# A change to a kernel

A Trainium2 kernel in raw Bass for eight cores. Each change is traced through the code before it is run; then its result is given, and at the end why.

## The inputs

From the reference program:

~~~python
D_MODEL = 1024
BATCH = 8
SEQ = 2048
DEPTH = 2
W_POOL = D_MODEL // 2
W_SSM = D_MODEL // 2
W_LRU = D_MODEL // 2
W_GMLP = D_MODEL // 2
N_BRANCH = 4
W_BRANCH = D_MODEL // 2
POOL_WINDOWS = (2, 4, 8, 16)
POOL_GROUPS = 4
POOL_GC = W_POOL // POOL_GROUPS
SSM_H = 16
SSM_G = W_SSM // SSM_H
SSM_P = 64
SSM_DT_MIN = 1e-3
SSM_DT_MAX = 1e-1
LRU_BLOCKS = 8
LRU_BC = W_LRU // LRU_BLOCKS
LRU_C = 8.0
CONV_W = 4
GMLP_CHUNK = 128
GMLP_GROUPS = 4
GMLP_GC = W_GMLP // GMLP_GROUPS
D_FF = 4 * D_MODEL
D_IN = W_POOL + W_SSM + 2 * W_LRU + 2 * W_GMLP
SPLITS = (W_POOL, W_POOL + W_SSM, W_POOL + W_SSM + W_LRU, W_POOL + W_SSM + 2 * W_LRU)
EPS = 1e-6
def setup_inputs(seed: int = 0) -> dict:
    key = jax.random.key(seed)
    it = iter(jax.random.split(key, 48))
    nk = lambda: next(it)
    f32 = jnp.float32
    def nrm(shape, scale):
        return jax.random.normal(nk(), shape, f32) * scale
    def gain(shape):
        return 1.0 + 0.05 * jax.random.normal(nk(), shape, f32)
    Dp = DEPTH
    n_idx = jnp.arange(SSM_P, dtype=f32)
    lam_re = -0.5 + 0.01 * jax.random.normal(nk(), (Dp, 2, SSM_G, SSM_P), f32)
    lam_im = jnp.pi * n_idx + 0.01 * jax.random.normal(nk(), (Dp, 2, SSM_G, SSM_P), f32)
    log_dt = jax.random.uniform(nk(), (Dp, 2, SSM_G), f32, np.log(SSM_DT_MIN), np.log(SSM_DT_MAX))
    a0 = jax.random.uniform(nk(), (Dp, 2, W_LRU), f32, 0.9, 0.999)
    s0 = a0 ** (1.0 / LRU_C)
    lru_lam = jnp.log(s0) - jnp.log1p(-s0)
    return {
        'x': nrm((BATCH, SEQ, D_MODEL), 1.0),
        'c': nrm((BATCH, D_MODEL), 1.0),
        'ada_w': nrm((Dp, D_MODEL, 6 * D_MODEL), 0.5 * D_MODEL ** -0.5),
        'ada_b': nrm((Dp, 6 * D_MODEL), 0.02),
        'norm1_g': gain((Dp, D_MODEL)),
        'w_in': nrm((Dp, D_MODEL, D_IN), D_MODEL ** -0.5),
        'pool_w': nrm((Dp, POOL_GROUPS, POOL_GC, POOL_GC), POOL_GC ** -0.5),
        'pool_scale': gain((Dp, W_POOL)),
        'ssm_lam_re': lam_re,
        'ssm_lam_im': lam_im,
        'ssm_log_dt': log_dt,
        'ssm_b_re': nrm((Dp, SSM_G, SSM_P, SSM_H), (2 * SSM_H) ** -0.5),
        'ssm_b_im': nrm((Dp, SSM_G, SSM_P, SSM_H), (2 * SSM_H) ** -0.5),
        'ssm_c_re': nrm((Dp, 2, SSM_G, SSM_H, SSM_P), (2 * SSM_P) ** -0.5),
        'ssm_c_im': nrm((Dp, 2, SSM_G, SSM_H, SSM_P), (2 * SSM_P) ** -0.5),
        'ssm_d': nrm((Dp, W_SSM), 0.5),
        'ssm_glu_w': nrm((Dp, W_SSM, W_SSM), W_SSM ** -0.5),
        'ssm_glu_b': nrm((Dp, W_SSM), 0.02),
        'lru_conv_w': nrm((Dp, CONV_W, W_LRU), CONV_W ** -0.5),
        'lru_conv_b': nrm((Dp, W_LRU), 0.02),
        'lru_wa': nrm((Dp, 2, LRU_BLOCKS, LRU_BC, LRU_BC), LRU_BC ** -0.5),
        'lru_ba': nrm((Dp, 2, W_LRU), 0.02),
        'lru_wx': nrm((Dp, 2, LRU_BLOCKS, LRU_BC, LRU_BC), LRU_BC ** -0.5),
        'lru_bx': nrm((Dp, 2, W_LRU), 0.02),
        'lru_lam': lru_lam,
        'gmlp_norm_g': gain((Dp, W_GMLP)),
        'gmlp_ws': nrm((Dp, GMLP_GROUPS, GMLP_CHUNK, GMLP_CHUNK), 0.5 * GMLP_CHUNK ** -0.5),
        'gmlp_bs': gain((Dp, GMLP_GROUPS, GMLP_CHUNK)),
        'w_branch': nrm((Dp, N_BRANCH, W_BRANCH, D_MODEL), W_BRANCH ** -0.5),
        'w_gate': nrm((Dp, D_MODEL, N_BRANCH * D_MODEL), D_MODEL ** -0.5),
        'b_gate': nrm((Dp, N_BRANCH * D_MODEL), 0.02),
        'w_out': nrm((Dp, D_MODEL, D_MODEL), D_MODEL ** -0.5),
        'norm2_g': gain((Dp, D_MODEL)),
        'w_ff1': nrm((Dp, D_MODEL, D_FF), D_MODEL ** -0.5),
        'w_ff2': nrm((Dp, D_FF, D_MODEL), D_FF ** -0.5),
        'final_g': gain((D_MODEL,)),
    }
~~~

## The kernel

This version passes the check below. Parts that the changes do not touch are left out, as marked.

~~~python
import itertools
import numpy as np
from contextlib import ExitStack
import concourse.bass as bass
import concourse.mybir as mybir
from concourse.bass_utils import run_bass_kernel_spmd
F32 = mybir.dt.float32
BF16 = mybir.dt.bfloat16
I32 = mybir.dt.int32
AF = mybir.ActivationFunctionType
ALU = mybir.AluOpType
L = 2048
D = 1024
DEPTH = 2
# ... lines 15 to 23 left out
        self.sem = stack.enter_context(nc.semaphore(name))
# ... lines 25 to 29 left out
    def mark(self, *event):
        self.count += self.step
        self.counted[(self.name,) + event] = self.count
        return self.step
# ... lines 34 to 39 left out
    def wait_ge(self, flag, *event):
        value = flag.at(*event)
        if value > self.passed.get(flag.name, 0):
            self.e.wait_ge(flag.sem, value)
            self.passed[flag.name] = value
# ... lines 45 to 51 left out
    def f32(self, cols):
        a = self.ap[:, self.top:self.top + cols]
        self.top += cols
        self.peak = max(self.peak, self.top)
        assert self.top <= self.words, f"arena overflow {self.top} > {self.words}"
        return a
# ... lines 58 to 63 left out
def weights_in(nc):
    dram_in = lambda name, shape: nc.dram_tensor(name, list(shape), F32, kind="ExternalInput").ap()
    x_d = dram_in("x", [L, D])
    cb_d = dram_in("cb", [8, 128])
    pm_d = dram_in("pm", [128, 20 * 128])
    Wd = []
    for l in range(DEPTH):
        Wd.append(dict(
# ... lines 72 to 75 left out
            ssc=dram_in(f"ssc{l}", [128, 3 * 64]),
# ... lines 77 to 94 left out
def plan_sbuf(A):
    B = Bufs()
    B.ident = A.f32(128)
    B.onesb = A.bf16(128)
    B.pcol = [A.f32(PVROWS) for _ in range(DEPTH)]
    B.modt = [A.f32(48) for _ in range(DEPTH)]
    B.modA = [A.f32(16) for _ in range(DEPTH)]
    B.cond = A.f32(8)
    B.epsc = A.f32(1)
    B.halfpi = A.f32(1)
    B.onec = A.f32(1)
    B.magicc = A.f32(1)
    B.signs = A.f32(2)
    B.quarter = A.f32(1)
    B.turnsc = A.f32(2)
    B.ident3 = A.bf16(192)
    h_top = A.top
    B.hT = A.bf16(8 * L).rearrange("p (c t) -> p c t", c=8)
    x_top = A.top
    B.xT = A.f32(8 * L).rearrange("p (c t) -> p c t", c=8)
    top = A.top
    fixed = top + 16384
    def rms_bufs(R):
        R.rt = A.f32(512)
# ... lines 119 to 125 stand in the diff
    B.cbt = A.f32(128)
    B.xtok = [A.f32(D) for _ in range(3)]
    assert A.top <= fixed
    A.top = front
    B.zt = A.bf16(4 * L).rearrange("p (c i k) -> p c i k", c=4, i=8)
    B.s_rms = Bufs()
    rms_bufs(B.s_rms)
    A.top = fixed - 2048
    B.wss = A.bf16(8 * 512).rearrange("p (k n) -> p k n", k=8)
    A.top = fixed
    B.prm = A.f32(1664)
    B.pr, B.pi = [B.prm[:, i * 576:(i + 1) * 576].rearrange("p (n t) -> p n t", n=64) for i in range(2)]
    B.fre, B.fim, B.phi8, B.rho8 = [B.prm[:, 1152 + i * 64:1216 + i * 64] for i in range(4)]
    B.iot = B.prm[:, 1408:1664]
    B.ssb = A.f32(256).rearrange("p (v g h) -> p v g h", v=2, g=8)
    B.scc = A.f32(512).rearrange("p (v d g h) -> p v d g h", v=2, d=2, g=8)
    B.c1b = A.bf16(256).rearrange("p (d g h) -> p d g h", d=2, g=8)
    B.ssd = A.f32(32)
    B.dm = A.f32(128).rearrange("p (g h) -> p g h", g=8)
    B.bb = [A.f32(256).rearrange("p (d g h) -> p d g h", d=2, g=8) for _ in range(2)]
    B.bx = A.bf16(16 * 240).rearrange("p (d g m) -> p d g m", d=2, g=8)
    scr = A.top
    B.tv = [A.f32(1024) for _ in range(2)]
    B.BTo = A.bf16(16 * 192).rearrange("p (n m) -> p n m", n=16)
    B.Cst = [A.bf16(16 * 128).rearrange("p (n m) -> p n m", n=16) for _ in range(2)]
    B.kst = [A.bf16(128).rearrange("p (g h) -> p g h", g=8) for _ in range(2)]
    prep_end = A.top
    B.angs = [B.BTo.rearrange("p n m -> p (n m)")[:, i * 1024:(i + 1) * 1024] for i in range(2)]
    A.top = scr
    B.ssc = A.f32(192).rearrange("p (i n) -> p i n", i=3)
    B.par = [A.f32(64) for _ in range(6)]
    B.pw = [A.f32(576).rearrange("p (n t) -> p n t", n=64) for _ in range(4)]
    B.iot_i = A.f32(256)
    assert A.top <= prep_end
    A.top = prep_end
    A.top = fixed
    B.wgm = A.bf16(8 * 1024).rearrange("p (k n) -> p k n", k=8)
    B.wpo = A.bf16(8 * 512).rearrange("p (k n) -> p k n", k=8)
    B.pmb = A.bf16(20 * 128).rearrange("p (g v t) -> p g v t", g=4, v=5)
    B.pwb = A.bf16(4 * 128).rearrange("p (g d) -> p g d", g=4)
    B.gng = A.f32(512)
    B.gws = A.bf16(4 * 128).rearrange("p (g q) -> p g q", g=4)
    B.gbs = A.bf16(512)
    mix2 = A.top
    A.top = x_top
    B.U = [A.bf16(8 * 256).rearrange("p (g k) -> p g k", g=8) for _ in range(2)]
    B.BT = [A.bf16(16 * 192).rearrange("p (n m) -> p n m", n=16) for _ in range(2)]
    B.Ca = [A.bf16(16 * 128).rearrange("p (n m) -> p n m", n=16) for _ in range(2)]
    B.Cb = [A.bf16(16 * 128).rearrange("p (n m) -> p n m", n=16) for _ in range(2)]
    B.Ml = A.bf16(32 * 128).rearrange("p (g m) -> p g m", g=32)
    B.rho = A.f32(64)
    B.cosT = [A.bf16(1024) for _ in range(2)]
    B.sinT = [A.bf16(1024) for _ in range(2)]
    B.xa = [A.bf16(1024) for _ in range(2)]
    B.xs = [A.bf16(1024) for _ in range(2)]
    B.yast = [A.bf16(512), A.bf16(512)]
    assert A.top <= top, (A.top, top)
    A.top = top
    B.G = [A.bf16(1024).rearrange("p (g k) -> p g k", g=4) for _ in range(2)]
    B.Pp = [[A.bf16(4 * 258).rearrange("p (g k) -> p g k", g=4) for _ in range(2)] for _ in range(2)]
    B.guT = A.bf16(4 * L).rearrange("p (c t) -> p c t", c=4)
    B.gv = A.f32(8 * 512).rearrange("p (n c) -> p n c", n=8)
    B.utok = A.bf16(16 * 512).rearrange("p (n c) -> p n c", n=16)
    B.vn = [A.bf16(512), A.bf16(512)]
    assert A.top <= fixed, (A.top, fixed)
    A.top = mix2
    B.ygt = [A.bf16(1024).rearrange("p (g k) -> p g k", g=4) for _ in range(2)]
    B.pooled = [A.bf16(512) for _ in range(2)]
    B.gsq = A.f32(512)
    B.ssq = A.f32(16)
    B.ydst = [A.bf16(512).rearrange("p (g q) -> p g q", g=4) for _ in range(2)]
    A.top = x_top
    B.ygT = A.bf16(4 * L).rearrange("p (c i k) -> p c i k", c=4, i=8)
    B.wgl = A.bf16(4 * 512).rearrange("p (k n) -> p k n", k=4)
    B.sg = [A.f32(512), A.f32(512)]
    B.ybst = [A.bf16(L) for _ in range(2)]
    B.macc = B.xT
    A.top = top
    B.zrp = A.f32(L + 4)
    B.xc = A.f32(L)
    B.xcb = A.bf16(L)
    B.rr, B.ii, B.a2, B.hsum = [A.f32(L) for _ in range(4)]
    B.ycst = A.bf16(L)
    B.cl, B.cl2, B.lt1, B.lt2 = A.f32(8), A.f32(8), A.f32(8), A.f32(8)
    B.yk = A.bf16(4 * L).rearrange("p (c t) -> p c t", c=4)
    B.sgt = [A.f32(512), A.f32(512)]
    B.mtmp = [A.f32(512), A.f32(512)]
    B.wgb = [A.bf16(8 * 128).rearrange("p (k n) -> p k n", k=8) for _ in range(3)]
    B.wbb = [A.bf16(4 * 128).rearrange("p (k n) -> p k n", k=4) for _ in range(3)]
    B.wlr = [A.bf16(8 * 256).rearrange("p (k n) -> p k n", k=8) for _ in range(2)]
    B.lbd = A.bf16(16 * 128).rearrange("p (i c) -> p i c", i=16)
    A.top = top
    B.mrg = A.bf16(8 * L).rearrange("p (c t) -> p c t", c=8)
    B.xin = [A.f32(L) for _ in range(2)]
    B.wob = [A.bf16(8 * 128).rearrange("p (k n) -> p k n", k=8) for _ in range(2)]
    A.top = h_top
    B.h2 = A.bf16(8 * 1024).rearrange("p (c t) -> p c t", c=8)
    B.w1b = [A.bf16(8 * 512).rearrange("p (k n) -> p k n", k=8) for _ in range(2)]
    A.top = top
    B.w2b = [A.bf16(16 * 128).rearrange("p (k n) -> p k n", k=16) for _ in range(3)]
    B.f1 = A.bf16(16 * 1024).rearrange("p (c t) -> p c t", c=16)
    B.fsq = [A.f32(512), A.f32(512)]
    A.top += 512
    B.f_rms = Bufs()
    rms_bufs(B.f_rms)
    assert A.top == fixed
    A.top = top
    B.osq = A.bf16(8 * 512).rearrange("p (c t) -> p c t", c=8)
    B.ort = A.f32(512)
    B.yn = A.f32(8 * 512).rearrange("p (c t) -> p c t", c=8)
    B.otok = [A.f32(D), A.f32(D)]
    return B
def emit_program(table):
    nc = bass.Bass("TRN2", target_bir_lowering=False)
    x_d, cb_d, pm_d, Wd = weights_in(nc)
# ... lines 241 to 245 left out
    prm_d = nc.dram_tensor("prmscr", [DEPTH, 128, 1664], F32, kind="Internal").ap()
    bt_d = nc.dram_tensor("btscr", [DEPTH, 4, 128, 3072], BF16, kind="Internal").ap()
    c_d = nc.dram_tensor("cscr", [DEPTH, 4, 2, 128, 2048], BF16, kind="Internal").ap()
    k_d = nc.dram_tensor("kscr", [DEPTH, 32, 16, 15, 16], BF16, kind="Internal").ap()
    ang_d = nc.dram_tensor("angscr", [DEPTH, 16, 128, 1024], BF16, kind="Internal").ap()
    counted = {}
    with ExitStack() as st:
        AW = 53000
        arena_t = st.enter_context(nc.sbuf_tensor("arena", [128, AW], F32))
        A = Arena(arena_t[:], AW)
        banks = [st.enter_context(nc.psum_tensor(f"ps{i}", [128, 512], F32))[:] for i in range(8)]
        block = st.enter_context(nc.Block())
        B = plan_sbuf(A)
        flag = lambda name, step=1: Flag(nc, st, name, table, counted, step)
        joined = {e: flag("join_" + e) for e in ("pe", "act", "dve", "pool", "sp")}
# ... lines 261 to 263 left out
        pv_tr = flag("pv_tr")
        pcol_ok = flag("pcol_ok")
# ... lines 266 to 278 stand in the diff
        r_xn = flag("r_xn")
        h_ok = flag("h_ok")
# ... lines 281 to 288 left out
        sc_in = flag("sc_in", 16)
# ... lines 290 to 292 left out
        prm_out = flag("prm_out", 16)
# ... lines 294 to 297 left out
        a_pw = flag("a_pw")
# ... lines 299 to 302 left out
        a_c = flag("a_c")
        a_km = flag("a_km")
        a_k = flag("a_k")
        a_tx = flag("a_tx")
        a_ta = flag("a_ta")
        a_fr = flag("a_fr")
# ... lines 309 to 311 left out
        k_out = flag("k_out", 16)
# ... lines 313 to 360 left out
        def join(P, who, stage):
            P.e.drain().then_inc(joined[who].sem, joined[who].mark(stage))
            for other in joined:
# ... lines 364 to 370 stand in the diff
            if k < 8:
                return [("gu", (k - 4) * 4 + j) for j in range(4)] + [("sv", 2 * (k - 5) + j) for j in range(2) if k > 4]
# ... lines 373 to 380 left out
        def pe_rms(P, l, which, tt, R):
# ... lines 382 to 384 left out
            for c in range(8):
                mm = P.e.matmul(banks[0], lhsT=B.onesb, rhs=R.sq[:, c, :], start=c == 0, stop=c == 7)
# ... lines 387 to 405 stand in the diff
            for i in range(2 * (s - 3), 2 * (s - 2)) if 3 <= s <= 6 else []:
                P.wait_ge(a_bx, l, q)
                if i >= 2:
                    P.wait_ge(a_bt, l, q, i - 2)
                elif q > 0:
                    P.wait_ge(a_k, l, q - 1) if i == 0 else P.wait_ge(a_bt, l, q - 1, 7)
                elif l > 0:
                    P.wait_ge(joined["dve"], ("merge", 0))
                for h in range(2):
                    d, g = (i * 2 + h) // 8, (i * 2 + h) % 8
                    blk0 = 0 if d == 0 else 7
                    mm = pe.matmul(pb[i % 2][:, h * 192:(h + 1) * 192], lhsT=B.bx[:, d, g, blk0 * 16:blk0 * 16 + 128], rhs=B.ident3, start=True, stop=True)
                mm.then_inc(a_btm.sem, a_btm.mark(l, q, i))
            if s == 6:
                P.wait_ge(a_c1, l, q)
                P.wait_ge(a_bt, l, q, 6)
                for g in range(8):
                    pe.matmul(pb[0][:, g * 32:g * 32 + 16], lhsT=B.bx[:, 0, g, 0:128], rhs=B.c1b[:, 0, g, :], start=True, stop=False)
                    pe.matmul(pb[0][:, g * 32:g * 32 + 16], lhsT=B.bx[:, 1, g, 0:128], rhs=B.c1b[:, 1, g, :], start=False, stop=True)
                    mm = pe.matmul(pb[0][0:112, g * 32 + 16:g * 32 + 32], lhsT=B.bx[:, 1, g, 128:240], rhs=B.c1b[:, 1, g, :], start=True, stop=True)
                mm.then_inc(a_km.sem, a_km.mark(l, q))
        def pe_front(P, l):
            pe = P.e
            def zs_tile(tt):
                P.wait_ge(w_in, l, "wss")
                P.wait_ge(h_ok, l, 0, tt)
                for j in range(4):
                    i = tt * 4 + j
                    if i >= 3:
                        P.wait_ge(p_act if i % 2 == 1 else p_dve, l, "zs", i - 3)
# ... lines 436 to 453 stand in the diff
                    pe_state(P, l, k)
                if k >= 3 and k % 2 == 1:
# ... lines 456 to 460 left out
        def pe_fill(P, l, kind, n):
# ... lines 462 to 466 left out
            if kind == "utok":
                P.wait_ge(w_po, l)
                for kc in range(8):
                    mm = pe.matmul(bank, lhsT=B.hT[:, kc, n * 128:(n + 1) * 128], rhs=B.wpo[:, kc, :], start=kc == 0, stop=kc == 7)
            elif kind == "gv":
                P.wait_ge(w_gm, l)
                for kc in range(8):
                    mm = pe.matmul(bank, lhsT=B.hT[:, kc, n * 128:(n + 1) * 128], rhs=B.wgm[:, kc, 512:1024], start=kc == 0, stop=kc == 7)
            elif kind == "gu":
                P.wait_ge(w_gm, l)
                j, tt = n % 4, n // 4
                for kc in range(8):
                    mm = pe.matmul(bank, lhsT=B.wgm[:, kc, j * 128:(j + 1) * 128], rhs=B.hT[:, kc, tt * 512:(tt + 1) * 512], start=kc == 0, stop=kc == 7)
            elif kind == "sv":
# ... lines 481 to 483 left out
                for g in range(4):
                    pe.matmul(bank[:, g * 128:(g + 1) * 128], lhsT=B.vn[n % 2][:, g * 128:(g + 1) * 128], rhs=B.gws[:, g, :], start=True, stop=False)
                    mm = pe.matmul(bank[:, g * 128:(g + 1) * 128], lhsT=B.onesb[0:1, :], rhs=B.gbs[0:1, g * 128:(g + 1) * 128], start=False, stop=True)
            elif kind == "po":
# ... lines 488 to 490 left out
                for n4 in range(4):
                    nt = tt * 4 + n4
                    srcs = [ns for ns in (nt - 1, nt, nt + 1) if 0 <= ns < 16]
                    for i, ns in enumerate(srcs):
                        v = 0 if ns == nt - 1 else 2 if ns == nt + 1 else 3 if nt == 0 else 4 if nt == 15 else 1
                        mm = pe.matmul(bank[:, n4 * 128:(n4 + 1) * 128], lhsT=B.utok[:, ns, g * 128:(g + 1) * 128], rhs=B.pmb[:, g, v, :], start=i == 0, stop=i == len(srcs) - 1)
            else:
# ... lines 498 to 500 left out
                mm = pe.matmul(bank, lhsT=B.pwb[:, g, :], rhs=B.pooled[n % 2], start=True, stop=True)
            mm.then_inc(p_mm.sem, p_mm.mark(l, kind, n))
        def pe_state(P, l, u):
# ... lines 504 to 509 left out
            for v in range(2):
                for g in range(4):
                    g8 = (B4 % 2) * 4 + g
                    mm = pe.matmul(banks[v * 2 + g // 2][:, (g % 2) * 256:(g % 2 + 1) * 256], lhsT=B.BT[q % 2][:, d * 8 + g8, v * 64:v * 64 + 128], rhs=B.U[q % 2][:, g8, :], start=True, stop=True)
                mm.then_inc(s_x.sem, s_x.mark(l, u) if v == 1 else s_x.mark(l, u, "X"))
        def pe_output(P, l, b):
# ... lines 516 to 522 left out
            for g in range(4):
# ... lines 524 to 526 left out
                for d in range(2):
                    pe.matmul(dst, lhsT=B.Ca[q % 2][:, d * 8 + g8], rhs=B.Pp[d][0][:, g, 1:257], start=False, stop=False)
                    mm = pe.matmul(dst, lhsT=B.Cb[q % 2][:, d * 8 + g8], rhs=B.Pp[d][1][:, g, 1:257], start=False, stop=d == 1)
                mm.then_inc(s_y.sem, s_y.mark(l, b) if g == 3 else s_y.mark(l, b, g))
        def pe_glu(P, l):
# ... lines 532 to 534 left out
            for i in range(16):
# ... lines 536 to 538 left out
                for kc in range(4):
                    mm = pe.matmul(banks[6 + i % 2], lhsT=B.wgl[:, kc, ob * 128:(ob + 1) * 128], rhs=B.ygT[:, kc, 2 * ti:2 * ti + 2, :].rearrange("p i k -> p (i k)"), start=kc == 0, stop=kc == 3)
                mm.then_inc(glu_mm.sem, glu_mm.mark(l, i))
        def pe_tile(P, l, t):
# ... lines 543 to 547 left out
            for kc in range(8):
                mm = pe.matmul(banks[4 + t % 2], lhsT=B.wgb[w % 3][:, kc, :], rhs=B.hT[:, kc, tt * 512:(tt + 1) * 512], start=kc == 0, stop=kc == 7)
# ... lines 550 to 553 left out
            for kc in range(4):
                mm = pe.matmul(banks[6 + t % 2], lhsT=B.wbb[w % 3][:, kc, :], rhs=B.yk[:, kc, tt * 512:(tt + 1) * 512], start=kc == 0, stop=kc == 3)
            mm.then_inc(m_mm.sem, m_mm.mark(l, "proj", t))
        def pe_lru_in(P, l, j, part):
            P.wait_ge(w_lr[j % 2], l, j)
            for tt in range(4):
# ... lines 560 to 563 left out
                for kc in range(8):
                    mm = P.e.matmul(banks[tt], lhsT=B.wlr[j % 2][:, kc, part * 128:(part + 1) * 128], rhs=B.hT[:, kc, tt * 512:(tt + 1) * 512], start=kc == 0, stop=kc == 7)
# ... lines 566 to 575 left out
        def pe_merge(P, l):
# ... lines 577 to 595 left out
            for do in range(8):
                P.wait_ge(wo_in[do % 2], l, do)
                for tt in range(4):
# ... lines 599 to 601 left out
                    for kc in range(8):
                        P.wait_ge(m_mrg, l, kc, tt)
                        mm = pe.matmul(banks[i % 4], lhsT=B.wob[do % 2][:, kc, :], rhs=B.mrg[:, kc, tt * 512:(tt + 1) * 512], start=kc == 0, stop=kc == 7)
                    mm.then_inc(m_mm.sem, m_mm.mark(l, "out", i))
        def pe_program(pe):
            P = Prog(pe)
            P.wait_ge(consts, "all")
            for l in range(DEPTH):
                P.wait_ge(pv_in, l)
                pe.transpose(out=banks[l][:, 0:128], in_=B.pvt[l][:, 0, :], identity=B.ident)
                pe.transpose(out=banks[l][:, 128:160], in_=B.pvt[l][0:32, 1, :], identity=B.ident[0:32, 0:32]).then_inc(pv_tr.sem, pv_tr.mark(l))
# ... lines 613 to 633 stand in the diff
                pe_front(P, l)
                join(P, "pe", ("zs", l))
                pe_mix(P, l)
# ... lines 637 to 643 left out
                for p in range(4):
                    hf = p // 2
                    for fc in range(16):
                        fi = p * 4 + fc // 4
                        P.wait_ge(w1_in[fi % 2], l, fi)
                        for t2 in range(2):
# ... lines 650 to 653 left out
                            for kc in range(8):
                                mm = pe.matmul(banks[2 + g % 3], lhsT=B.w1b[fi % 2][:, kc, fc % 4 * 128:(fc % 4 + 1) * 128], rhs=B.h2[:, kc, t2 * 512:(t2 + 1) * 512], start=kc == 0, stop=kc == 7)
                            mm.then_inc(f_mm.sem, f_mm.mark(l, "f1", g))
                    for do in range(8):
                        di = p * 8 + do
                        P.wait_ge(w2_in[di % 3], l, di)
                        for t2 in range(2):
# ... lines 661 to 663 left out
                            for fc in range(16):
                                P.wait_ge(f_dve, l, "f1", (p * 16 + fc) * 2 + t2)
                                mm = pe.matmul(banks[5 + o % 2], lhsT=B.w2b[di % 3][:, fc, :], rhs=B.f1[:, fc, t2 * 512:(t2 + 1) * 512], start=fc == 0, stop=fc == 15)
                            mm.then_inc(f_mm.sem, f_mm.mark(l, "x", o))
                            if o == 17:
# ... lines 669 to 676 stand in the diff
                for c in range(8):
                    mm = pe.matmul(banks[0], lhsT=B.onesb, rhs=B.osq[:, c, :], start=c == 0, stop=c == 7)
                mm.then_inc(o_pe.sem, o_pe.mark("sum", tt))
                P.wait_ge(o_dve, "yn", tt)
                for n4 in range(4):
                    n = tt * 4 + n4
                    for cg in range(2):
                        bank = banks[2 + (n * 2 + cg) % 4]
                        if n >= 2:
                            P.wait_ge(o_act if cg == 0 else o_dve, "ot", n - 2)
                        for c4 in range(4):
                            tr = pe.transpose(out=bank[:, c4 * 128:(c4 + 1) * 128], in_=B.yn[:, cg * 4 + c4, n4 * 128:(n4 + 1) * 128], identity=B.ident)
                        tr.then_inc(o_pe.sem, o_pe.mark("tr", n, cg))
        def act_rms_sq(P, l, which, tt, R):
            if tt >= 1:
                P.wait_ge(r_sum, l, which, tt - 1)
            P.e.activation(out=R.sq, in_=B.xT[:, :, tt * 512:(tt + 1) * 512], func=AF.Square).then_inc(r_sq.sem, r_sq.mark(l, which, tt))
        def act_rms_rt(P, l, which, tt, R):
# ... lines 695 to 697 left out
            P.e.activation(out=R.rt, in_=banks[0], func=AF.Sqrt, bias=B.epsc[:, 0:1], scale=1.0 / D).then_inc(r_rt.sem, r_rt.mark(l, which, tt))
# ... lines 699 to 726 left out
        def act_params(P, l):
# ... lines 728 to 740 left out
            act.activation(out=la, in_=ta, func=AF.Sin, scale=-TWO_PI).then_inc(a_act.sem, a_act.mark(l, "sn"))
            act.activation(out=B.phi8, in_=ta[:, :, 8], func=AF.Copy, scale=-1.0).then_inc(a_act.sem, a_act.mark(l, "phi8"))
            P.wait_ge(a_act, l, "abs")
            act.activation(out=xx, in_=xx, func=AF.Sin, scale=-TWO_PI, bias=B.halfpi[:, 0:1]).then_inc(a_act.sem, a_act.mark(l, "cs"))
        def act_prep(P, l, q, s):
            act = P.e
            pb = (banks[1], banks[7])
            for i in range(2 * (s - 3), 2 * (s - 2)) if 3 <= s <= 6 else []:
# ... lines 749 to 752 left out
                act.activation(out=B.BTo[:, 2 * i:2 * i + 2, :], in_=pb[i % 2][:, 0:384].rearrange("p (n m) -> p n m", n=2), func=AF.Copy).then_inc(a_bt.sem, a_bt.mark(l, q, i))
            if s >= 9:
                u = 4 * q + s - 9
                P.wait_ge(a_fr, l, u)
                if u % 4 < 2:
                    P.wait_ge(bt_out, l, q)
                else:
                    P.wait_ge(ang_out[u % 2], l, u - 2)
# ... lines 761 to 766 stand in the diff
                act.activation(out=B.tv[1], in_=B.tv[0], func=AF.Identity, bias=B.magicc[:, 0:1]).then_inc(a_ta.sem, a_ta.mark(l, u))
        def act_mix(P, l):
            act = P.e
            def states(u):
                b = u % 2
                for v, dst in ((0, B.xa[b]), (1, B.xs[b])):
# ... lines 773 to 778 left out
                    for h in range(2):
                        ev = act.activation(out=dst[:, h * 512:(h + 1) * 512], in_=banks[v * 2 + h], func=AF.Copy)
# ... lines 781 to 922 left out
        def act_program(act):
# ... lines 924 to 926 left out
            act.activation(out=B.cond, in_=banks[2][:, 0:8], func=AF.Silu).then_inc(cond_ok.sem, cond_ok.mark(0))
            act_params(P, 1)
# ... lines 929 to 937 stand in the diff
            full = lambda tt: slice(tt * 512, (tt + 1) * 512)
            half = lambda tt: slice((tt % 2) * 512, (tt % 2 + 1) * 512)
            for l in range(DEPTH):
# ... lines 941 to 974 left out
            for tt in range(4):
                if tt > 0:
                    P.wait_ge(o_pe, "sum", tt - 1)
                act.activation(out=B.osq, in_=B.xT[:, :, full(tt)], func=AF.Square).then_inc(o_act.sem, o_act.mark("sq", tt))
# ... lines 979 to 981 left out
                act.activation(out=B.ort, in_=banks[0], func=AF.Sqrt, bias=B.epsc[:, 0:1], scale=1.0 / D).then_inc(o_act.sem, o_act.mark("rt", tt))
                for n4 in range(4):
# ... lines 984 to 987 left out
                    act.activation(out=B.otok[n % 2][:, 0:512], in_=banks[2 + (n * 2) % 4], func=AF.Copy).then_inc(o_act.sem, o_act.mark("ot", n))
        def dve_rms(P, l, which, tt, R, mods=()):
# ... lines 990 to 994 left out
            for c in range(8):
# ... lines 996 to 998 left out
                    P.wait_ge(h_ok, l, which, tt - 1)
# ... lines 1000 to 1010 stand in the diff
                for j in (1, 3):
# ... lines 1012 to 1014 left out
            mods = range(24) if l + 1 < DEPTH else []
            for tt in range(4):
                dve_rms(P, l, 0, tt, B.s_rms)
# ... lines 1018 to 1029 stand in the diff
            ins.then_inc(a_dve.sem, a_dve.mark(*event))
            P.wait_ge(a_dve, *event)
        def dve_params(P, l):
            dve = P.e
            dt, lrdt, th, t1, t2, phi = B.par
            la, xx, ta, mg = B.pw
            lr, li = B.ssc[:, 0], B.ssc[:, 1]
            fre, fim = B.fre, B.fim
            step = itertools.count()
            then = lambda ins: dve_then(P, ins, l, "par", next(step))
            tt_ = lambda o, a, b, op: then(dve.tensor_tensor(out=o, in0=a, in1=b, op=op))
            over_t = lambda a: a.unsqueeze(2).to_broadcast([128, 64, 9])
            if l + 1 < DEPTH:
                P.wait_ge(prm_out, l + 1)
            else:
                P.wait_ge(a_pool, "iota")
                then(dve.tensor_copy(out=B.iot, in_=B.iot_i.bitcast(I32)))
            tau = B.iot[:, 0:9].unsqueeze(1).to_broadcast([128, 64, 9])
            P.wait_ge(a_act, l, "dt")
            tt_(lrdt, lr, dt, ALU.mult)
            dve.tensor_tensor(out=la, in0=over_t(lrdt), in1=tau, op=ALU.mult).then_inc(a_dve.sem, a_dve.mark(l, "la"))
            tt_(th, li, dt, ALU.mult)
            then(dve.tensor_scalar(out=t1, in0=th, scalar1=1.0 / TWO_PI, scalar2=MAGIC, op0=ALU.mult, op1=ALU.add))
            then(dve.tensor_scalar(out=t2, in0=th, scalar1=1.0 / TWO_PI, scalar2=None, op0=ALU.mult))
            then(dve.scalar_tensor_tensor(out=phi, in0=t1, scalar=MAGIC, in1=t2, op0=ALU.subtract, op1=ALU.subtract))
            then(dve.tensor_scalar(out=phi, in0=phi, scalar1=-1.0, scalar2=None, op0=ALU.mult))
            tt_(xx, over_t(phi), tau, ALU.mult)
            then(dve.tensor_scalar(out=ta, in0=xx, scalar1=MAGIC, scalar2=None, op0=ALU.add))
            dve.scalar_tensor_tensor(out=ta, in0=ta, scalar=MAGIC, in1=xx, op0=ALU.subtract, op1=ALU.subtract).then_inc(a_dve.sem, a_dve.mark(l, "fr"))
            P.wait_ge(a_act, l, "cs")
            tt_(B.pr, mg, xx, ALU.mult)
            tt_(B.pi, mg, la, ALU.mult)
            tt_(t1, lr, lr, ALU.mult)
            tt_(t2, li, li, ALU.mult)
            tt_(t1, t1, t2, ALU.add)
            then(dve.reciprocal(out=t1, in_=t1))
            then(dve.tensor_scalar(out=th, in0=B.pr[:, :, 1], scalar1=-1.0, scalar2=None, op0=ALU.add))
            tt_(fre, th, lr, ALU.mult)
            tt_(t2, B.pi[:, :, 1], li, ALU.mult)
            tt_(fre, fre, t2, ALU.add)
            tt_(fre, fre, t1, ALU.mult)
            tt_(fim, B.pi[:, :, 1], lr, ALU.mult)
            tt_(t2, th, li, ALU.mult)
            tt_(fim, fim, t2, ALU.subtract)
            dve.tensor_tensor(out=fim, in0=fim, in1=t1, op=ALU.mult).then_inc(a_pw.sem, a_pw.mark(l))
            P.wait_ge(a_pw, l)
        def dve_prep(P, l, q, s):
# ... lines 1077 to 1104 left out
            elif s < 3:
                d = s - 1
                tv = [t.rearrange("p (g j h) -> p g j h", g=8, j=8) for t in B.tv]
# ... lines 1108 to 1118 left out
                bx = dve.tensor_tensor(out=B.bx[:, d, :, blk0 * 16:blk0 * 16 + 128].rearrange("p g (j h) -> p g j h", j=8), in0=tv[0], in1=tv[1], op=ALU.add)
                bx.then_inc(a_bx.sem, a_bx.mark(l, q) if d == 1 else a_bx.mark(l, q, 0))
                P.wait_ge(a_bx, l, q) if d == 1 else P.wait_ge(a_bx, l, q, 0)
            elif s < 7:
                w, d = (s - 3) // 2, (s - 3) % 2
                tv = [t.rearrange("p (g j h) -> p g j h", g=8, j=8) for t in B.tv]
# ... lines 1125 to 1130 left out
                dve.tensor_tensor(out=tv[0], in0=prb, in1=c1 if w == 0 else c2, op=ALU.mult).then_inc(a_dve.sem, a_dve.mark(l, q, s, "m"))
                tt_(tv[1], pib, c2 if w == 0 else c1, ALU.mult)
                dve.tensor_tensor(out=B.Cst[w][:, d * 8:d * 8 + 8].rearrange("p n (i h) -> p n i h", i=8), in0=tv[0], in1=tv[1], op=ALU.add if w == 0 else ALU.subtract).then_inc(a_c.sem, a_c.mark(l, q, w, d))
                P.wait_ge(a_c, l, q, w, d)
            elif s == 7:
                bank = banks[1].rearrange("p (g e h) -> p g e h", g=16, e=2)[:, 0:8]
                P.wait_ge(a_km, l, q)
                if q > 0:
                    P.wait_ge(k_out, l, q - 1, 14)
                dve.tensor_tensor(out=B.kst[0], in0=B.dm, in1=bank[:, :, 0, :], op=ALU.add).then_inc(a_k.sem, a_k.mark(l, q, 0))
                dve.tensor_copy(out=B.kst[1][0:112], in_=bank[0:112, :, 1, :]).then_inc(a_k.sem, a_k.mark(l, q))
            if s >= 9:
# ... lines 1143 to 1156 stand in the diff
                    dve_unit(P, l, k - 1)
                for kind, n in fill_at(k) if k < 16 else []:
# ... lines 1159 to 1212 left out
        def dve_tile(P, l, t):
            dve = P.e
            w, b, tt = t // 4, t % 2, t % 4
            nb, dch = w // 8, w % 8
# ... lines 1217 to 1307 left out
        def mod_scale(P, l, last):
            P.wait_ge(mod_add, l, last)
            pc = B.pcol[l]
            for i, (s, g) in enumerate(((8, R_N1G), (32, R_N2G))):
                P.e.scalar_tensor_tensor(out=B.modA[l][:, i * 8:i * 8 + 8], in0=B.modt[l][:, s:s + 8], scalar=1.0, in1=pc[:, g:g + 8], op0=ALU.add, op1=ALU.mult).then_inc(
                    mod_add.sem, mod_add.mark(l, "A", i))
        def dve_program(dve):
# ... lines 1315 to 1319 left out
            dve.memset(B.quarter[0:64], 0.25)
            dve.memset(B.quarter[64:128], 0.0)
# ... lines 1322 to 1325 left out
            for l in range(DEPTH):
                P.wait_ge(pv_tr, l)
                dve.tensor_copy(out=B.pcol[l], in_=banks[l][:, 0:PVROWS]).then_inc(pcol_ok.sem, pcol_ok.mark(l))
            P.wait_ge(pcol_ok, 1)
            dve.tensor_copy(out=B.ident3[:, 0:128], in_=B.ident).then_inc(pcol_ok.sem, pcol_ok.mark("id3"))
# ... lines 1331 to 1346 stand in the diff
            full = lambda tt: slice(tt * 512, (tt + 1) * 512)
            for l in range(DEPTH):
# ... lines 1349 to 1396 left out
        def lru_weights(P, l, j):
            if j >= 2:
                P.wait_ge(u_mm, l, "zg", j - 2, 3)
            P.e.dma_start(out=B.wlr[j % 2], in_=Wd[l]["wlr"][j].rearrange("p (k n) -> p k n", k=8)).then_inc(w_lr[j % 2].sem, w_lr[j % 2].mark(l, j))
        def merge_weights(P, l, w):
# ... lines 1402 to 1404 left out
            P.e.dma_start(out=B.wgb[b], in_=Wd[l]["wgate"][k, dch].rearrange("p (k n) -> p k n", k=8)).then_inc(wg_in[b].sem, wg_in[b].mark(l, w, "g"))
            P.e.dma_start(out=B.wbb[b], in_=Wd[l]["wbr"][k, dch].rearrange("p (k n) -> p k n", k=4)).then_inc(wg_in[b].sem, wg_in[b].mark(l, w))
        def pool_program(pool):
# ... lines 1408 to 1412 left out
            pool.memset(B.onec, 1.0)
            pool.memset(B.magicc, MAGIC)
            P.wait_ge(consts, "ones")
            pool.affine_select(out=B.ident, in_=B.ident, pattern=[[-1, 128]], compare_op=ALU.is_equal, fill=0.0, base=0, channel_multiplier=1).then_inc(consts.sem, consts.mark("id"))
            pool.drain().then_inc(consts.sem, consts.mark("all"))
# ... lines 1418 to 1423 stand in the diff
                W = Wd[l]
                if l == 0:
# ... lines 1426 to 1429 left out
                    P.wait_ge(prm_out, 0)
# ... lines 1431 to 1433 left out
                    P.wait_ge(k_out, 0, 3, 14)
# ... lines 1435 to 1497 left out
        def mod_weights(P, l, n):
            nb = 5 if l == 0 else 3
            if n >= nb:
                P.wait_ge(mod_mm, l, n - nb)
            P.e.dma_start(out=B.awq[n % nb], in_=Wd[l]["adaw"][:, n * 256:(n + 1) * 256].rearrange("(kc p) n -> p kc n", p=128)).then_inc(aq_in[n % nb].sem, aq_in[n % nb].mark(l, n))
        def sp_prep_in(P, l, q):
            if q > 0:
                P.wait_ge(a_c, l, q - 1, 1, 1)
            P.e.dma_start(out=B.ssb, in_=Wd[l]["ssb"].rearrange("p (v g h) -> p v g h", v=2, g=32)[:, :, q * 8:q * 8 + 8, :]).then_inc(sb_in.sem, sb_in.mark(l, q))
            P.e.dma_start(out=B.scc, in_=Wd[l]["sscc"].rearrange("p (v d n h) -> p v d n h", v=2, d=2, n=32)[:, :, :, q * 8:q * 8 + 8, :]).then_inc(sC_in.sem, sC_in.mark(l, q))
        def sp_prep(P, l, q, s):
            if s in (4, 6):
                w = s // 2 - 2
                P.wait_ge(a_c, l, q, w, 1)
                P.e.dma_start(out=c_d[l, q, w], in_=B.Cst[w].rearrange("p n m -> p (n m)")).then_inc(c_out[w].sem, c_out[w].mark(l, q))
            if s == 6:
                if q < 3:
# ... lines 1515 to 1528 stand in the diff
            P.wait_ge(c_out[1], l, 3)
            P.wait_ge(k_out, l, 3, 14)
# ... lines 1531 to 1543 left out
        def sp_y(P, l, nb):
            for tt in range(4):
                if nb > 0:
                    P.wait_ge(m_mm, l, "proj", (nb * 8 - 1) * 4 + tt)
                P.e.dma_start(out=B.yk[:, :, tt * 512:(tt + 1) * 512], in_=y_d[BRANCHES[nb], :, :, tt * 512:(tt + 1) * 512]).then_inc(y_in[tt].sem, y_in[tt].mark(l, nb))
        def sp_program(sp):
            P = Prog(sp)
            for l in range(DEPTH):
                sp.dma_start(out=B.pvt[l][:, 0, :], in_=Wd[l]["pv"][0:128, :]).then_inc(pv_in.sem, pv_in.mark(l, "lo"))
                sp.dma_start(out=B.pvt[l][0:32, 1, :], in_=Wd[l]["pv"][128:160, :]).then_inc(pv_in.sem, pv_in.mark(l))
                P.wait_ge(pv_in, l)
            sp.dma_start(out=B.cbt[0:8, :], in_=cb_d).then_inc(cb_in.sem, cb_in.mark(0))
# ... lines 1556 to 1574 stand in the diff
                W = Wd[l]
                for c in range(8):
                    sp.dma_start(out=xs_d[c], in_=B.xT[:, c, :]).then_inc(xs_out.sem, xs_out.mark(l, c))
                for n in range(24) if l == 0 else []:
                    for s in steps_at(24 + n):
                        sp_prep(P, 0, s // 13, s % 13)
                for j in range(4):
                    P.wait_ge(p_act if j % 2 == 0 else p_dve, l, "zs", 12 + j)
                    sp.dma_start(out=zs_d[j * 8:(j + 1) * 8].rearrange("g h i k -> (g h) (i k)"), in_=B.zt[:, j].rearrange("p i k -> p (i k)")).then_inc(zs_out.sem, zs_out.mark(l, j))
# ... lines 1584 to 1587 left out
                join(P, "sp", ("zs", l))
                sp_units(P, l, 0)
                sp_angles(P, l, 0)
                sp.dma_start(out=B.rho, in_=prm_d[l, :, 1344:1408]).then_inc(rho_in.sem, rho_in.mark(l))
                sp_angles(P, l, 1)
                for j in range(8):
                    sp.dma_start(out=B.Ml[j * 16:(j + 1) * 16].rearrange("h g (i x) -> h g i x", i=8), in_=k_d[l, :, :, 7 - j:15 - j, :].rearrange("g h i x -> h g i x")).then_inc(ml_in.sem, ml_in.mark(l, j))
# ... lines 1595 to 1758 left out
~~~

## The check

Each version is built for the chip and then run in the instruction-level simulator with its race detector on. The run must end, and the outputs must be finite and agree with the reference within bounds. A version can fail by a data race, a semaphore race, a deadlock, NaN or inf, wrong values, a read of memory that it has not written, or a refusal by the build. The simulator fills memory that was never written with NaN and refuses most reads of bytes that still belong to an earlier tile. The race detector takes semaphore waits and drains, with what follows from them, as order. Queue order serves between TensorE's matmuls and transposes, except in the row-tile case below; on another engine it does not order a compute instruction's write after an earlier compute instruction's read, whatever the distance. It also counts as data races, when nothing orders them, two engines on one PSUM bank and 32-partition quadrant, reads included; two matmuls from different row tiles of one tiling mode into one bank and quadrant; and two Pool instructions in which different Q7 cores both read or both write the same 16 partitions, the cores being counted from each operand's start partition. A wait on an engine's compute instruction covers its earlier compute instructions. Most reads of SBUF or PSUM bytes last written under another tensor's name are refused, padding included.

## Change 1, to the kernel above

~~~diff
--- before.py
+++ after.py
@@ -119,7 +119,6 @@
         R.tmp = [A.f32(512), A.f32(512)]
         R.sq = A.bf16(8 * 512).rearrange("p (c t) -> p c t", c=8)
     B.awq = [A.f32(8 * 256).rearrange("p (k n) -> p k n", k=8) for _ in range(3)]
-    B.mrow = [A.f32(256) for _ in range(2)]
     front = A.top
     B.awq += [A.f32(8 * 256).rearrange("p (k n) -> p k n", k=8) for _ in range(2)]
     B.pvt = [A.f32(256).rearrange("p (a b) -> p a b", a=2) for _ in range(DEPTH)]
@@ -266,13 +265,10 @@
         cond_ok = flag("cond_ok")
         mod_mm = flag("mod_mm")
         aq_in = [flag(f"aq_in{i}", 16) for i in range(5)]
-        mod_ev = flag("mod_ev")
-        mod_tr = flag("mod_tr")
         mod_add = flag("mod_add")
         x_in = [flag(f"x_in{i}", 16) for i in range(3)]
         x_tr = flag("x_tr")
-        x_cp_dve = flag("x_cp_dve")
-        x_cp_act = flag("x_cp_act")
+        x_cp = flag("x_cp")
         r_sq = flag("r_sq")
         r_sum = flag("r_sum")
         r_rt = flag("r_rt")
@@ -364,7 +360,7 @@
                 if other != who:
                     P.wait_ge(joined[other], stage)
         def steps_at(n):
-            return range(max(0, 2 * (n - 3)), 2 * (n - 2)) if n < 24 else range(min(52, 42 + (n - 24)), min(52, 43 + (n - 24)))
+            return range(5 * max(0, n - 4) // 4, 5 * max(0, n - 3) // 4) if n < 24 else range(25 + 9 * (n - 24) // 8, 25 + 9 * (n - 23) // 8)
         def fill_at(k):
             if k < 4:
                 return [("gv", 2 * k), ("utok", 2 * k), ("gv", 2 * k + 1), ("utok", 2 * k + 1)]
@@ -387,19 +383,11 @@
             mm.then_inc(r_sum.sem, r_sum.mark(l, which, tt))
         def pe_mod(P, l, n):
             nb = 5 if l == 0 else 3
-            if n < 24:
-                P.wait_ge(aq_in[n % nb], l, n)
-                if n > 0:
-                    P.wait_ge(mod_ev, l, n - 1)
+            P.wait_ge(aq_in[n % nb], l, n)
+            for c in range(2):
                 for kc in range(8):
-                    mm = P.e.matmul(banks[6][0:1, 0:256], lhsT=B.cond[:, kc:kc + 1], rhs=B.awq[n % nb][:, kc, :], start=kc == 0, stop=kc == 7)
-                mm.then_inc(mod_mm.sem, mod_mm.mark(l, n))
-            if n > 0:
-                P.wait_ge(mod_ev, l, n - 1)
-                for c in range(2):
-                    k = (n - 1) * 2 + c
-                    mm = P.e.matmul(banks[5][:, k:k + 1], lhsT=B.mrow[(n - 1) % 2][0:1, c * 128:(c + 1) * 128], rhs=B.onec[0:1, 0:1], start=True, stop=True)
-                mm.then_inc(mod_tr.sem, mod_tr.mark(l, n - 1))
+                    mm = P.e.matmul(banks[5][:, 2 * n + c:2 * n + c + 1], lhsT=B.awq[n % nb][:, kc, c * 128:(c + 1) * 128], rhs=B.cond[:, kc:kc + 1], start=kc == 0, stop=kc == 7)
+            mm.then_inc(mod_mm.sem, mod_mm.mark(l, n))
         def pe_prep(P, l, q, s):
             pe = P.e
             pb = (banks[1], banks[7])
@@ -436,18 +424,18 @@
                     for kc in range(8):
                         mm = pe.matmul(banks[2 + i % 3], lhsT=B.wss[:, kc, j * 128:(j + 1) * 128], rhs=B.hT[:, kc, tt * 512:(tt + 1) * 512], start=kc == 0, stop=kc == 7)
                     mm.then_inc(p_mm.sem, p_mm.mark(l, "zs", i))
-            mods = range(25) if l + 1 < DEPTH else []
+            mods = range(24) if l + 1 < DEPTH else []
             pe_rms(P, l, 0, 0, B.s_rms)
             for tt in range(4):
                 if tt < 3:
                     pe_rms(P, l, 0, tt + 1, B.s_rms)
                 for n in mods[tt * 6:tt * 6 + 6]:
                     pe_mod(P, l + 1, n)
-                    for s in steps_at(24 + n):
+                    for s in steps_at(23 + n):
                         pe_prep(P, 0, s // 13, s % 13)
                 zs_tile(tt)
-            for n in mods[24:]:
-                pe_mod(P, l + 1, n)
+            for s in steps_at(47) if l + 1 < DEPTH else []:
+                pe_prep(P, 0, s // 13, s % 13)
         def pe_mix(P, l):
             for k in range(18):
                 if k > 0 and k < 16:
@@ -613,21 +601,21 @@
             P.wait_ge(cb_in, 0)
             pe.transpose(out=banks[2][:, 0:8], in_=B.cbt[0:8, :], identity=B.ident[0:8, 0:8]).then_inc(pv_tr.sem, pv_tr.mark("cb"))
             P.wait_ge(cond_ok, 0)
-            for i in range(25):
+            for i in range(24):
                 pe_mod(P, 0, i)
                 if i < 16:
                     P.wait_ge(x_in[i % 3], i)
                     for cg in range(2):
                         bank = banks[(0, 2, 3, 4)[(i * 2 + cg) % 4]]
                         if i >= 2:
-                            P.wait_ge(x_cp_dve if cg == 0 else x_cp_act, i - 2)
+                            P.wait_ge(x_cp, i - 2, cg)
                         else:
                             P.wait_ge(pcol_ok, 1)
                         for c4 in range(4):
                             c = cg * 4 + c4
                             tr = pe.transpose(out=bank[:, c4 * 128:(c4 + 1) * 128], in_=B.xtok[i % 3][:, c * 128:(c + 1) * 128], identity=B.ident)
                         tr.then_inc(x_tr.sem, x_tr.mark(i, cg))
-                for s in steps_at(i) if i < 24 else []:
+                for s in steps_at(i - 1):
                     pe_prep(P, 0, s // 13, s % 13)
             join(P, "pe", "setup")
             for l in range(DEPTH):
@@ -669,8 +657,8 @@
                                 pe_rms(P, l, 1, 2, B.f_rms)
                             if o == 22:
                                 pe_rms(P, l, 1, 3, B.f_rms)
-                            if l + 1 < DEPTH and o % 16 < 13:
-                                pe_prep(P, l + 1, p, o % 16)
+                            if l + 1 < DEPTH and 1 <= o % 16 < 14:
+                                pe_prep(P, l + 1, p, o % 16 - 1)
                 join(P, "pe", ("mlp", l))
             for tt in range(4):
                 P.wait_ge(o_act, "sq", tt)
@@ -761,6 +749,14 @@
                 act.activation(out=B.angs[u % 2], in_=B.tv[1], func=AF.Sin, scale=B.turnsc[:, u % 2:u % 2 + 1]).then_inc(a_sin.sem, a_sin.mark(l, u))
             if 8 <= s < 12:
                 u = 4 * q + s - 8
+                n0 = (u % 2) * 32 + (u // 2) * 4
+                if u % 4 > 0:
+                    P.wait_ge(a_fr, l, u - 1)
+                else:
+                    P.wait_ge(a_c, l, q, 1, 1)
+                for g in range(4):
+                    tx = act.activation(out=B.tv[0][:, g * 256:(g + 1) * 256], in_=B.iot, func=AF.Identity, scale=B.phi8[:, n0 + g:n0 + g + 1], bias=B.quarter[:, 0:1])
+                    tx.then_inc(a_tx.sem, a_tx.mark(l, u) if g == 3 else a_tx.mark(l, u, g))
                 P.wait_ge(a_tx, l, u)
                 if u % 4 > 0:
                     P.wait_ge(a_sin, l, u - 1)
@@ -929,9 +925,9 @@
             for n in range(24):
                 if n == 2:
                     act_params(P, 0)
-                if n < 16:
-                    P.wait_ge(x_tr, n, 1)
-                    act.activation(out=B.xT[:, 4:8, n * 128:(n + 1) * 128], in_=banks[(0, 2, 3, 4)[(n * 2 + 1) % 4]].rearrange("p (c t) -> p c t", c=4), func=AF.Copy).then_inc(x_cp_act.sem, x_cp_act.mark(n))
+                for cg in range(2) if n < 16 else []:
+                    P.wait_ge(x_tr, n, cg)
+                    act.activation(out=B.xT[:, cg * 4:cg * 4 + 4, n * 128:(n + 1) * 128], in_=banks[(0, 2, 3, 4)[(n * 2 + cg) % 4]].rearrange("p (c t) -> p c t", c=4), func=AF.Copy).then_inc(x_cp.sem, x_cp.mark(n, cg))
                 for s in steps_at(n):
                     act_prep(P, 0, s // 13, s % 13)
             join(P, "act", "setup")
@@ -1000,11 +996,6 @@
                 a = (8 if which == 1 else 0) + c
                 dve.scalar_tensor_tensor(out=R.tmp[c % 2], in0=B.xT[:, c, sl], scalar=B.modA[l][:, a:a + 1], in1=R.rt, op0=ALU.mult, op1=ALU.mult).then_inc(
                     r_xn.sem, r_xn.mark(l, which, tt, c))
-        def dve_mod(P, l, n):
-            P.wait_ge(mod_mm, l, n)
-            if n >= 2:
-                P.wait_ge(mod_tr, l, n - 2)
-            P.e.tensor_copy(out=B.mrow[n % 2][0:1, :], in_=banks[6][0:1, 0:256]).then_inc(mod_ev.sem, mod_ev.mark(l, n))
         def dve_front(P, l):
             dve = P.e
             def zs_out_(tt):
@@ -1018,12 +1009,11 @@
                 if tt > 0:
                     zs_out_(tt - 1)
                 for n in mods[tt * 6:tt * 6 + 6]:
-                    dve_mod(P, l + 1, n)
                     for s in steps_at(24 + n):
                         dve_prep(P, 0, s // 13, s % 13)
             zs_out_(3)
             if l + 1 < DEPTH:
-                P.wait_ge(mod_tr, l + 1, 23)
+                P.wait_ge(mod_mm, l + 1, 23)
                 dve.tensor_tensor(out=B.modt[l + 1], in0=banks[5][:, 0:48], in1=B.pcol[l + 1][:, R_ADAB:R_ADAB + 48], op=ALU.add).then_inc(mod_add.sem, mod_add.mark(l + 1, "sum"))
                 mod_scale(P, l + 1, "sum")
         def dve_then(P, ins, *event):
@@ -1143,14 +1133,6 @@
                 u = 4 * q + s - 9
                 P.wait_ge(a_ta, l, u)
                 dve.scalar_tensor_tensor(out=B.tv[1], in0=B.tv[1], scalar=MAGIC, in1=B.tv[0], op0=ALU.subtract, op1=ALU.subtract).then_inc(a_fr.sem, a_fr.mark(l, u))
-            if 8 <= s < 12:
-                u = 4 * q + s - 8
-                n0 = (u % 2) * 32 + (u // 2) * 4
-                if u % 4 > 0:
-                    P.wait_ge(a_fr, l, u - 1)
-                for g in range(4):
-                    tx = dve.tensor_scalar(out=B.tv[0][:, g * 256:(g + 1) * 256], in0=B.iot, scalar1=B.phi8[:, n0 + g:n0 + g + 1], scalar2=B.quarter[:, 0:1], op0=ALU.mult, op1=ALU.add)
-                    tx.then_inc(a_tx.sem, a_tx.mark(l, u) if g == 3 else a_tx.mark(l, u, g))
         def dve_mix(P, l):
             for k in range(17):
                 if k > 0:
@@ -1331,16 +1313,11 @@
             dve.tensor_scalar(out=B.ident3[:, 128:192], in0=B.ident[:, 0:64], scalar1=-1.0, scalar2=None, op0=ALU.mult).then_inc(pcol_ok.sem, pcol_ok.mark("id3n"))
             P.wait_ge(pcol_ok, "id3n")
             dve_params(P, 1)
+            dve_params(P, 0)
             for n in range(24):
-                if n == 2:
-                    dve_params(P, 0)
-                dve_mod(P, 0, n)
-                if n < 16:
-                    P.wait_ge(x_tr, n, 0)
-                    dve.tensor_copy(out=B.xT[:, 0:4, n * 128:(n + 1) * 128], in_=banks[(0, 2, 3, 4)[(n * 2) % 4]].rearrange("p (c t) -> p c t", c=4)).then_inc(x_cp_dve.sem, x_cp_dve.mark(n))
                 for s in steps_at(n):
                     dve_prep(P, 0, s // 13, s % 13)
-            P.wait_ge(mod_tr, 0, 23)
+            P.wait_ge(mod_mm, 0, 23)
             dve.tensor_tensor(out=B.modt[0], in0=banks[5][:, 0:48], in1=B.pcol[0][:, R_ADAB:R_ADAB + 48], op=ALU.add).then_inc(mod_add.sem, mod_add.mark(0, "sum"))
             mod_scale(P, 0, "sum")
             join(P, "dve", "setup")
@@ -1418,6 +1395,10 @@
             pool.iota(B.iot_i.bitcast(I32), pattern=[[1, 256]], base=0, channel_multiplier=0).then_inc(a_pool.sem, a_pool.mark("iota"))
             pool_pads(P, 0)
             for n in range(24):
+                if 3 <= n < 16:
+                    P.wait_ge(x_tr, n - 3, 1)
+                if n < 16:
+                    pool.dma_start(out=B.xtok[n % 3], in_=x_d[n * 128:(n + 1) * 128, :]).then_inc(x_in[n % 3].sem, x_in[n % 3].mark(n))
                 mod_weights(P, 0, n)
             join(P, "pool", "setup")
             for l in range(DEPTH):
@@ -1515,14 +1496,14 @@
                     sp_prep_in(P, l, q + 1)
                 P.wait_ge(a_bt, l, q, 7)
                 P.e.dma_start(out=bt_d[l, q], in_=B.BTo.rearrange("p n m -> p (n m)")).then_inc(bt_out.sem, bt_out.mark(l, q))
-            if s == 7:
-                P.wait_ge(a_k, l, q)
-                for blk in range(15):
-                    P.e.dma_start(out=k_d[l, q * 8:q * 8 + 8, :, 14 - blk, :].rearrange("g h x -> h g x"), in_=B.kst[blk // 8][blk % 8 * 16:blk % 8 * 16 + 16]).then_inc(k_out.sem, k_out.mark(l, q, blk))
             if s >= 9:
                 u = 4 * q + s - 9
                 P.wait_ge(a_sin, l, u)
                 P.e.dma_start(out=ang_d[l, u], in_=B.angs[u % 2]).then_inc(ang_out[u % 2].sem, ang_out[u % 2].mark(l, u))
+            if 8 <= s < 13:
+                P.wait_ge(a_k, l, q)
+                for blk in range(3 * (s - 8), 3 * (s - 7)):
+                    P.e.dma_start(out=k_d[l, q * 8:q * 8 + 8, :, 14 - blk, :].rearrange("g h x -> h g x"), in_=B.kst[blk // 8][blk % 8 * 16:blk % 8 * 16 + 16]).then_inc(k_out.sem, k_out.mark(l, q, blk))
         def sp_prep_done(P, l):
             P.wait_ge(bt_out, l, 3)
             P.wait_ge(c_out[0], l, 3)
@@ -1556,19 +1537,13 @@
             sp.dma_start(out=B.ssc, in_=Wd[1]["ssc"].rearrange("p (i n) -> p i n", i=3)).then_inc(sc_in.sem, sc_in.mark(1))
             sp.dma_start(out=B.ssd, in_=Wd[0]["ssd"]).then_inc(sd_in.sem, sd_in.mark(0))
             sp_prep_in(P, 0, 0)
-            for n in range(27):
-                if 3 <= n < 16:
-                    P.wait_ge(x_tr, n - 3, 1)
-                if n < 16:
-                    sp.dma_start(out=B.xtok[n % 3], in_=x_d[n * 128:(n + 1) * 128, :]).then_inc(x_in[n % 3].sem, x_in[n % 3].mark(n))
-                if n == 2:
-                    P.wait_ge(a_pw, 1)
-                    sp.dma_start(out=prm_d[1], in_=B.prm).then_inc(prm_out.sem, prm_out.mark(1))
-                    sp.dma_start(out=B.ssc, in_=Wd[0]["ssc"].rearrange("p (i n) -> p i n", i=3)).then_inc(sc_in.sem, sc_in.mark(0))
-                if n == 4:
-                    P.wait_ge(a_pw, 0)
-                    sp.dma_start(out=prm_d[0], in_=B.prm).then_inc(prm_out.sem, prm_out.mark(0))
-                for s in steps_at(n - 3):
+            P.wait_ge(a_pw, 1)
+            sp.dma_start(out=prm_d[1], in_=B.prm).then_inc(prm_out.sem, prm_out.mark(1))
+            sp.dma_start(out=B.ssc, in_=Wd[0]["ssc"].rearrange("p (i n) -> p i n", i=3)).then_inc(sc_in.sem, sc_in.mark(0))
+            P.wait_ge(a_pw, 0)
+            sp.dma_start(out=prm_d[0], in_=B.prm).then_inc(prm_out.sem, prm_out.mark(0))
+            for n in range(24):
+                for s in steps_at(n):
                     sp_prep(P, 0, s // 13, s % 13)
             join(P, "sp", "setup")
             for l in range(DEPTH):
~~~

### Trace

1. Hunks, in order.
- `plan_sbuf`: `B.mrow` goes, so `front` falls by 512 words.
- Flags: `mod_ev`, `mod_tr`, `x_cp_dve`, `x_cp_act` go; `x_cp` comes.
- `steps_at`: new spread of the 52 prep steps.
- `pe_mod`: 16 matmuls per n, straight into bank 5; bank 6 is dropped.
- `pe_front`: 24 mods; PE preps `steps_at(23 + n)`, with `steps_at(47)` at the end.
- PE setup: 24 trips, wait on `x_cp`, prep `steps_at(i - 1)`.
- PE MLP: prep step `o % 16 - 1`.
- `act_prep`: writes `tv[0]` (`a_tx`), formerly DVE work.
- ACT setup: copies both halves of x.
- DVE: `dve_mod`, the x copy and the `a_tx` block go; both params come first.
- Pool: issues the x loads.
- SP: k DMAs spread over s = 8..12; setup loop reshaped.

2. Space. `zt` takes 4096 words and `s_rms` 512+1024+2048 = 3584. With `awq` at 6144, that ends at top+13824, below `wss` at top+14336. The `f_rms` sum 3072+8192+1024+512+3584 = 16384 does not involve `mrow`, so `assert A.top == fixed` holds.

3. `steps_at` coverage. n=4 gives step 0; n=23 gives 23,24; n=24 gives 25; n=28 gives 29; n=29 gives range(30,31); n=47 gives 50,51. All 52 steps are covered once. PE in setup stops at `steps_at(22)`, step 22; its front begins with `steps_at(23)` = 23,24, which are q=1, s=10,11, where `pe_prep` does nothing. The setup join is unaffected.

4. `pe_mod`. lhsT is [128,128] fp32, rhs is `cond` [128,1], out is one fp32 column. Does `start=kc == 0` on a neighbouring column spoil a finished column? The Trainium skill (PSUM page) says the first matmul clears bits, not data, over the bank. The groups run one after another, so each finished column keeps its data. DVE reads bank 5 after `P.wait_ge(mod_mm, 0, 23)`, and the join precedes the next layer's writes. `awq` reuse waits on `mod_mm` at n-nb, now marked after the only reader. Closed.

5. x path. Pool writes `xtok[n % 3]` after `x_tr` (n-3,1), and PE had waited `x_in` before that transpose, so the shared DMA semaphore is drained. Bank (2i+cg)%4 is reused at i+2, after `P.wait_ge(x_cp, i - 2, cg)`. Bank 0 first use waits `pcol_ok` 1, and bank 2 follows `cond_ok`. Pool trip 5 needs `mod_mm` 0 and `x_tr` 2; neither needs a later Pool trip.

6. Params order. `dve_params(P, 0)` needs `prm_out` 1 (SP, after `a_pw` 1) and ACT's params at n=2. ACT's trips 0 and 1 need `x_tr` 0 and 1, and PE no longer needs DVE beyond `pcol_ok`. PE blocks at i=4 on `x_cp` 2 only until ACT leaves its params. No cycle shows in the printed lines.

7. `tv[0]` on ACT. Unit u=4q waits `a_c` (q,1,1), the last DVE read of `tv[0]` in that quarter. Units after it wait `a_fr` (u-1). `iot` and `phi8` are ordered through DVE, which waited `a_act` "cs", later than "phi8". The next activation waits `a_tx` (u). An Identity with [P,1] scale and bias computes scale*in+bias, as the ScalarE page of the Trainium skill states. DVE's `a_fr` waits `a_ta`, which follows the writes. Closed.

8. k DMAs. s=8 gives blocks 0..2 and s=12 gives 12..14. DVE at s=7 of the next q waits `k_out` (q-1,14), and the next q's DMAs wait `a_k` of that q, so counts do not mix.

9. Front, order of PE against ACT. PE at tt=0 runs n=0..5 with `steps_at(23 + n)`: steps 23 to 29. Then `zs_tile(0)`, then at tt=1 `pe_rms` 2, then n=6 with `steps_at(29)` = step 30 (q=2, s=4), whose matmuls mark `a_btm` for i=2,3. DVE keeps `steps_at(24 + n)`, so its tt=0 group ends with step 30.

Inside `zs_tile(0)`, i=3 has `P.wait_ge(p_act if i % 2 == 1 else p_dve, l, "zs", i - 3)`: it needs ACT's eviction of tile 0 item 0. So PE cannot reach step 30 until ACT has evicted zs 0. Does ACT evict it before its own step 30, which must wait for `a_btm` to read `pb[i % 2]`?

10. ACT's front body is left out (lines 699 to 726), and the diff does not change it, but the passing version constrains it. There, front steps were 42+n, and PE ran n=0..5 before `zs_tile(0)`. PE step 43 (s=4) waits `a_bt` (q,0) and step 45 (s=6) waits `a_bt` (q,6), so ACT had to run at least its steps of n=0..3 before waiting for zs 0; otherwise that version would hang. ACT's steps at tt=0 therefore came before its zs eviction.

The printed DVE front has the same shape: `dve_rms` tt, `zs_out_(tt - 1)`, then all six n of `mods[tt * 6:tt * 6 + 6]`. With that grouping on ACT, n=5 runs `steps_at(29)` = step 30 before zs 0 is evicted.

11. The cycle under that grouping. ACT stands at step 30, waiting for `a_btm` (0,2,2). PE emits it only after `zs_tile(0)`. PE stands there at i=3, waiting for `p_act` "zs" 0, which is behind ACT's step 30. DVE cannot help: i=3 asks for `p_act`. tt=2 repeats it: ACT's `steps_at(41)` gives step 44 (q=3, s=5), while PE stops at 43 before `zs_tile(2)`, whose i=11 waits `p_act` zs 8. At tt=1 the extra step is 37 (s=11), which needs no PE.

12. MLP. ACT's order there is also left out. PE's step 5 in quarter p=1 now follows `pe_rms` 3 at o=22, so an ACT that runs step 5 before its third square would stall. The printed lines do not settle that.

13. Weighing. The data orders of steps 4 to 8 close. The one-step lag of PE across the `zs_tile` boundary creates a wait cycle with ACT that the earlier alignment avoided; it does not depend on schedule. The remaining doubt is ACT's unprinted grouping, of which at least four of the six trips are forced by the earlier version. The forecast is a deadlock in the layer-0 front.

Verdict before the run: it deadlocks (chance of passing: 20 in 100).

### Result

The version deadlocked.

~~~text
DeadlockException: Deadlock detected!
simulate(): machine quiescent with 5 timeline(s) still parked — deadlock:
  Core 0: ACT waits for PE, PE waits for ACT.
  Core 0: ACT is stuck at I-14501 (EventSemaphore, just before kernel.py:741): a_btm (Sem156) is 18 and must be >= 19. PE I-934 (Matmult, kernel.py:405) would add 1, but comes 38 instructions after I-896, where PE is stuck; 45 more instructions would add to it.
  Core 0: PE is stuck at I-896 (EventSemaphore, just before kernel.py:425): p_act (Sem141) is 0 and must be >= 1. ACT I-14523 (Activation, kernel.py:700) would add 1, but comes 22 instructions after I-14501, where ACT is stuck; 211 more instructions would add to it.
  Core 0: DVE is stuck at I-18472 (EventSemaphore, just before kernel.py:997): h_ok (Sem127) is 8 and must be >= 9. ACT I-14507 (Activation, kernel.py:691) would add 1, but comes 6 instructions after I-14501, where ACT is stuck; 119 more instructions would add to it.
  Core 0: PL is stuck at I-22632 (EventSemaphore, just before kernel.py:1483): mod_mm (Sem111) is 30 and must be >= 31. PE I-931 (Matmult, kernel.py:389) would add 1, but comes 35 instructions after I-896, where PE is stuck; 17 more instructions would add to it.
  Core 0: SP is stuck at I-23364 (EventSemaphore, just before kernel.py:1493): a_c (Sem158) is 10 and must be >= 12. DVE I-18492 (TensorTensor, kernel.py:1123) would add 1, but comes 20 instructions after I-18472, where DVE is stuck; 21 more instructions would add to it.
~~~

## Trying a fix

Steps 9 to 11 found it: `a_btm` is 18 because q=2 has marked only i=0 and 1, and step 30 needs 19. PE is held at `p_act` 1. PE must emit ACT's steps before each `zs_tile`; `pe_prep` likewise moves ahead of the MLP's `pe_rms` calls, for the doubt of step 12.

~~~diff
--- before.py
+++ after.py
@@ -432,9 +432,7 @@
                 for n in mods[tt * 6:tt * 6 + 6]:
                     pe_mod(P, l + 1, n)
-                    for s in steps_at(23 + n):
+                    for s in steps_at(24 + n):
                         pe_prep(P, 0, s // 13, s % 13)
                 zs_tile(tt)
-            for s in steps_at(47) if l + 1 < DEPTH else []:
-                pe_prep(P, 0, s // 13, s % 13)
         def pe_mix(P, l):
             for k in range(18):
@@ -654,10 +652,10 @@
                                 mm = pe.matmul(banks[5 + o % 2], lhsT=B.w2b[di % 3][:, fc, :], rhs=B.f1[:, fc, t2 * 512:(t2 + 1) * 512], start=fc == 0, stop=fc == 15)
                             mm.then_inc(f_mm.sem, f_mm.mark(l, "x", o))
+                            if l + 1 < DEPTH and 1 <= o % 16 < 14:
+                                pe_prep(P, l + 1, p, o % 16 - 1)
                             if o == 17:
                                 pe_rms(P, l, 1, 2, B.f_rms)
                             if o == 22:
                                 pe_rms(P, l, 1, 3, B.f_rms)
-                            if l + 1 < DEPTH and 1 <= o % 16 < 14:
-                                pe_prep(P, l + 1, p, o % 16 - 1)
                 join(P, "pe", ("mlp", l))
             for tt in range(4):
~~~

PE now emits steps 25 to 30 before `zs_tile(0)` and 38 to 44 before `zs_tile(2)`, so ACT's waits are met first. Steps 23 and 24, skipped at the seam, are s=10 and 11, where `pe_prep` does nothing. In the MLP, step 5 needs only ACT's step 4 and now precedes `pe_rms` 3. The risk is a race in ACT's new writes of `tv[0]`, or an unprinted order of evictions in the MLP; both look smaller than the fault cured. Chance of passing: 76 in 100.

The patched version passed the check.

The run confirms that the deadlock is gone; the patched version was not run on a chip. `steps_at(24 + n)` cures the fault and gives up PE's one-trip lag in the front. "before each `zs_tile`" is too broad: steps 37, 50 and 51 need no PE. "needs only ACT's step 4" is false: `pe_prep` also waits for `a_bx`. The MLP move guesses at left-out lines, and no run tested it alone.

## Why change 1 failed

The deciding rule comes from the code and the message: each in-order stream waits for an increment that stands behind the other stream's stop. Before the change, `steps_at(24 + n)` on PE issued the group's steps ahead of `zs_tile`. A chip would hang too; the Trainium skill names unsatisfiable semaphore waits as a cause of hangs.

The trace in hindsight. Steps 9 to 11 decided it, and the message confirms their pair of waits.

Step 7 misstates one detail: `a_c` (q,1,1) marks DVE's last read of `tv[0]` before unit 4q, not the last in the quarter, since the `a_fr` instructions read `tv[0]` again at s=9 to 12. The order it derives still holds. In step 6, "PE no longer needs DVE beyond `pcol_ok`" holds only for PE's trips before its first matmuls of `pe_prep`: from prep step 3 on, `pe_prep` waits for DVE's `a_bx`. Steps 10 and 11 rested on ACT's left-out grouping. The earlier version forced ACT's steps 42 to 45, four of six trips; the trips beyond were an inference, which ACT's stop now settles.

The second stall of step 11, ACT's step 44 against PE's 43 at tt=2, was not reached before the repair; the patched version removes it too, since PE's n=17 runs step 44 before `zs_tile(2)`. On the MLP doubt of step 12: the patched version keeps `o % 16 - 1` but runs `pe_prep` before `pe_rms`, and passes.

To carry over. When one engine's share of interleaved steps is delayed by a trip, check every group boundary where that engine next waits for the consumer of those steps, and see that each delayed step whose result the consumer needs before it can give the awaited signal is issued before that wait.
